# A change to a kernel

A Trainium2 kernel in raw Bass. Each change is traced through the code before it is run; then its result is given, and at the end why.

## The inputs

From the reference program:

~~~python
D_MODEL = 1024
BATCH = 1
SEQ = 512
DEPTH = 1
D_MIX = D_MODEL
SB_HEAD_DIM = 64
D_SB = D_MIX // 2
SB_HEADS = D_SB // SB_HEAD_DIM
BLOCK_Q = 128
D_LRU = D_MIX // 4
LRU_BLOCKS = 4
LRU_BLOCK = D_LRU // LRU_BLOCKS
LRU_CONV_WIDTH = 4
LRU_C = 8.0
D_CONF = D_MIX // 4
CONF_CONV_WIDTH = 31
D_IN = 3 * D_SB + 2 * D_LRU + 2 * D_CONF
N_GROUPS = 4
EXPERTS_PER_GROUP = 8
N_EXPERTS = N_GROUPS * EXPERTS_PER_GROUP
TOP_K_FINE = 2
D_EXPERT = D_MODEL // 2
MOE_BLOCK = 256
EPS = 1e-6
CTX_LEN = 256
GRID_W = 64
MIX_W = D_MODEL
F_W = MIX_W // 2
F_GROUPS = 4
F_GROUP_W = F_W // F_GROUPS
DN_W = MIX_W - F_W
DN_HEADS = 4
DK = DN_W // DN_HEADS
DV = DN_W // DN_HEADS
QK_W = DN_HEADS * DK
V_W = DN_HEADS * DV
CONV_CH = 2 * QK_W + V_W
W_IN = F_W + CONV_CH + V_W + 4 * DN_HEADS
CONV_K = 3
CHUNK = 64
N_EXPERTS_2 = N_GROUPS * EXPERTS_PER_GROUP
TOP_K = 2
D_EXPERT_2 = D_MODEL // 2
MOE_BLOCK_2 = 128
_drawn_inputs = setup_inputs
def setup_inputs(seed=0):
    out = dict(first_inputs(seed))
    for name, value in second_inputs(seed + 1).items():
        if name != "x":
            out[name + "_2"] = value
    return out
def setup_inputs(seed=0):
    import zlib
    import numpy as np
    out = dict(_drawn_inputs(seed))
    spreads = {}
    factors = {'lru_ba': 8.0,
     'lru_bx': 6.032,
     'conf_ln_b': 3.786,
     'conf_pw_b': 2.976,
     'ctx_2': 8.0,
     'c_ctx_2': 8.0,
     'b_mod_2': 6.599,
     'norm1_g_2': 8.0,
     'onorm_g_2': 8.0,
     'norm2_g_2': 8.0,
     'b_group_2': 8.0,
     'b_router_2': 8.0,
     'final_g_2': 2.84}
    for name, (base, spread) in spreads.items():
        noise = np.random.default_rng([zlib.crc32(name.encode()), seed]).standard_normal(out[name].shape)
        drawn = base * np.exp(spread * noise) if base else spread * noise
        out[name] = jnp.asarray(drawn.astype(out[name].dtype))
    for name, factor in factors.items():
        out[name] = (out[name] * factor).astype(out[name].dtype)
    return out
~~~

## The kernel

This version passes the check below. Parts that the changes do not touch are left out, as marked.

~~~python
from contextlib import ExitStack
import concourse.bass as bass
from concourse import mybir
ALU = mybir.AluOpType
ACT = mybir.ActivationFunctionType
F32 = mybir.dt.float32
I32 = mybir.dt.int32
U32 = mybir.dt.uint32
AX = mybir.AxisListType.X
P = 128
T = 512
D = 1024
KD = D // P
TT = T // P
HD = 64
# ... lines 16 to 30 left out
RANK = [next(_rest) if r is None else r for r in RANK]
# ... lines 32 to 35 left out
LASTB = [{p: n for n, (p, _) in enumerate(b)} for b in BLOCKS]
FIRSTB = [{p: n for n, (p, _) in reversed(list(enumerate(b)))} for b in BLOCKS]
# ... lines 38 to 49 left out
PARAMS = [
    ("g1", KD), ("gq", 1), ("gk", 1), ("lcw", 2 * CW), ("lcb", 2), ("lba", 2), ("lbx", 2), ("lam", 2),
# ... lines 52 to 63 left out
MATS = ["ident", "ones", "lt", "le", "ge", "gtd", "ltd", "gtl", "ltl", "blk", "nge", "nones", "blk16"]
# ... lines 65 to 77 left out
def build(nc, a, out):
    with ExitStack() as ctx:
# ... lines 80 to 82 left out
        def S(name):
            if name not in sems:
                sems[name] = ctx.enter_context(nc.semaphore(name))
            return sems[name]
# ... lines 87 to 91 left out
        mats = sb("mats", [P, len(MATS), P])
        rw = sb("rw", [P, 2, KD, NR])
        gw = sb("gw", [P, KD, 16])
        smallf = sb("smallf", [P, 740])
        smalli = sb("smalli", [P, 144 + NOV + 1 + NE], I32)
        psum = [ctx.enter_context(nc.psum_tensor(f"bank{i}", [P, 512], F32)) for i in range(8)]
        modd = dram("modd", (2, 6 * D))
        xnd = [dram(f"xnd{m}", (T, D)) for m in range(2)]
        yd = [dram(f"yd{m}", (2 * T, D)) for m in range(2)]
        x2d = dram("x2d", (T, D))
        diag = dram("diag", (2, 16, 8, 16, 16))
        M = {n: mats[:, i, :] for i, n in enumerate(MATS)}
        def pcol(name, j=0, w=1):
            c = PCOL[name][0] + j
            return par[:, c:c + w]
# ... lines 107 to 119 left out
        eps, one, gq8, lam8, lamt = small(1), small(1), small(1), small(2), small(4)
        ssq, rstd, cs = small(4), small(4), small(2 * KD)
        mAn, mBn, mAp, mBp = small(KD), small(KD), small(KD), small(KD)
        aX, aC = small(KD), small(KD)
        mc = chunks(small(8 * KD), KD)
        MC = ["x0", "x1", "x3", "x4", "x3p", "x4p", "c0", "c1"]
# ... lines 126 to 147 left out
        for n, u in enumerate(U_MOD):
            plain[u] = cols(a["w_mod"], n)
        for n, u in enumerate(U_IN):
# ... lines 151 to 155 left out
        second = [cols(a["w_in_2"], n) for n in (2, 1, 3, 0, 4)]
        second += [a["dft"].rearrange("(c p) n -> p c n", p=P)]
        U_K, U_Q, U_V, U_FX, U_Z, U_DFT = range(U_F, U_F + 6)
        second += [None, None, None] + [cols(a["w_out_2"], n) for n in range(2)]
        U_TILES, U_OUT2 = U_F + 6, U_F + 9
        for n, v in enumerate(second):
            plain[U_F + n] = v
        U_MOE[1] = U_F + len(second)
        used_by = {}
        def unit(u, rows=KD):
            s = u % RING
            return ring[:, s * UNIT:(s + 1) * UNIT].rearrange("p (c n) -> p c n", c=rows)
# ... lines 168 to 180 left out
        def home(m, j, p):
            i = STREAM[m].index((j, p))
            rows = 4 if j == 2 else KD
            if m == 0:
                return unit(U_MOE[0] + i, rows), landed(U_MOE[0] + i)
            spot, turn = SPOT[i % NBUF], i // NBUF
            if spot < RING:
                sem, count = landed(U_MOE[1] + spot)
                return unit(U_MOE[1] + spot, rows), (sem, count + 16 * turn)
            sem, earlier = ((S("ctx_in"), 1), (S("ctx_w"), 2), (S("held"), 0))[spot - RING]
            return area(ARENA[spot - RING], 0, UNIT).rearrange("p (c n) -> p c n", c=rows), (sem, 16 * (earlier + turn + 1))
        def spent(m, j, p):
            return S("gu_done") if j < 2 else S("y_done"), BASE[m] + LASTB[m][p] + 1
        for i, (j, p) in enumerate(STREAM[0]):
# ... lines 195 to 201 left out
        far = area(2, 3712, P)
# ... lines 203 to 230 left out
        x_tok = chunks(area(1, 0, 4096), D)
        xn_tok = chunks(area(2, 0, 4096), D)
# ... lines 233 to 260 left out
        at_block = [chunks(area(5, 1536, 2 * TT * (n + 1)), n + 1) for n in NBLK]
        from_block = [chunks(area(5, 2048, 2 * TT * (n + 1)), n + 1) for n in NBLK]
        over = area(5, 0, NE * (T // CAP - 1)).rearrange("p (e j) -> p e j", e=NE)
        in_place, in_soon = (chunks(area(*at, 2 * TT * CAP), CAP) for at in ((5, 512), (4, 3072)))
# ... lines 265 to 270 stand in the diff
        hT0 = chunks(area(0, 0, 4096), T)
        wkc, wvc = (chunks(area(i, 0, 4096), 512) for i in (0, 2))
        hTc = chunks(area(3, 0, 2048), CTX)
        csq = chunks(area(3, 2048, 2048), CTX)
# ... lines 275 to 283 left out
        ZC = {i: n for n, i in enumerate((0, 1, 4, 5, 6, 7, 9, 10, 11))}
# ... lines 285 to 287 left out
        junk = area(5, 1536, D)
# ... lines 289 to 323 left out
        g2row, b2row = area(3, 0, D), area(3, 2 * D, D)
        mixt = [area(3, D + 512 * i, 512) for i in range(2)]
        def heads(ap):
            return ap.rearrange("p (h n) -> p h n", h=4)
        def hd(ap, h):
            return ap[:, P * h:P * h + P]
# ... lines 330 to 344 left out
        def _(pe):
# ... lines 346 to 350 left out
            def colsum(banks, name, mat, tiles, ready, val, n=T):
                b = banks.deal(pe, name)
                pe.wait_ge(S(ready), val)
                for i, t in enumerate(tiles):
                    mm = pe.matmul(b[:, 0:n], mat, t, start=(i == 0), stop=(i == len(tiles) - 1))
# ... lines 356 to 362 left out
            def four(banks, name, si, lhs, rhs):
                b = banks.deal(pe, f"{name}{si}")
                for h in range(4):
                    mm = pe.matmul(hd(b, h), lhs(h) if callable(lhs) else hd(lhs, h),
                                   rhs(h) if callable(rhs) else hd(rhs, h), start=True, stop=True)
# ... lines 368 to 370 left out
            def context():
# ... lines 372 to 401 left out
                for n in range(4, 12):
                    w = wkc if n < 8 else wvc
                    if n == 5:
                        b = CV.deal(pe, "cums")
                        pe.wait_ge(S("gval"), 1)
                        for t in range(TC):
                            pe.matmul(b[:, 8 * t:8 * t + 4], M["le"], gval[:, t, 0:4], start=True, stop=True)
                            pe.matmul(b[:, 8 * t + 4:8 * t + 8], M["ge"], gval[:, t, 4:8], start=True, stop=True)
# ... lines 410 to 425 left out
                for n, tiles in enumerate(pairs_c):
                    both = [(d, 2 * n + d, Zc[d], slice(P * tiles[d], P * tiles[d] + P), tiles[d]) for d in range(2)]
                    yield
                    for d, si, z, tok, tau in both:
                        four(CV, "row", si, lambda h: gval[:, tau, 4 * d + h:4 * d + h + 1].to_broadcast([P, P]),
                             lambda h: M["le"] if d == 0 else M["ge"])
# ... lines 432 to 435 left out
                    for d, si, z, tok, tau in both:
                        b = CV.deal(pe, f"DT{si}")
                        pe.wait_ge(S("dl_ready"), si + 1)
                        for h in range(4):
                            mm = pe.transpose(hd(b, h), hd(z[ZC[5]], h), M["ident"])
# ... lines 441 to 529 left out
                    used(U_MOD[n], V, f"mod{n}")
            b = C.deal(pe, "ss_x")
            pe.wait_ge(S("consts"), 3)
            for k in range(0, KD, 2):
# ... lines 534 to 540 stand in the diff
                pe.wait_ge(S("h_ready"), k + 1)
                mm = pe.matmul(b[:, :], w[:, k, 0:P], xT[:, k, :], start=(k == 0), stop=(k == KD - 1))
            mm.then_inc(V.full, 1)
            feature(V, "xr1", w, P, xT)
# ... lines 545 to 547 left out
            w = use(U_IN[4])
            for c in range(2):
                feature(C, f"cg{c}", w, 256 + P * c, xT)
            for c in range(2):
# ... lines 552 to 558 stand in the diff
                    pe.matmul(b[:, :], lbd[:, 2 * g + c, :], xconv[:, c, :], start=True, stop=True)\
                      .then_inc(C.full, 1)
            for n in range(8):
                if n == 4:
# ... lines 563 to 596 left out
            def scores(h):
# ... lines 598 to 600 left out
                r = HD * (h % 2)
                for c in (0, 1, 3, 2):
                    pe.matmul(zpart(z, c), qk[r:r + HD, 4 + h // 2, P * c:P * c + P],
                              qk[r:r + HD, h // 2, P * c:T], start=(c != 3), stop=False,
                              skip_group_check=True)
                for c in range(4):
                    mm = pe.matmul(zpart(z, c)[:, 0:P], M["ident"], far, start=False, stop=True,
# ... lines 608 to 618 left out
            def values(h):
                o = psum[6 + (h // 2) % 2]
                r = HD * (h % 2)
# ... lines 622 to 626 left out
                for c in range(4):
                    mm = pe.matmul(o[r:r + HD, P * c:T], vtok[:, c, HD * h:HD * h + HD], kpart(wb[h % 2], c),
                                   start=(c == 0), stop=(c == 3), skip_group_check=True)
                mm.then_inc(S("o_ready"), 1)
            pe.wait_ge(S("lam_neg"), 2)
# ... lines 632 to 646 left out
            def turn_tile(m, t):
                pe.wait_ge(V.free, V.at(f"out{'AB'[m]}1{t}"))
                for half in range(2):
                    b = C.deal(pe, f"turn{m}{t}{half}")
                    for j in range(4):
                        k = 4 * half + j
                        mm = pe.transpose(hd(b, j), x_tok[:, t, P * k:P * k + P], M["ident"])
# ... lines 654 to 828 left out
            def spin(bank, count):
                for _ in range(count):
                    pe.matmul(bank[:, :], M["ident"], mats[:, 0:4, :], start=True, stop=True)
            def moe(m):
# ... lines 833 to 855 left out
                if m:
# ... lines 857 to 864 left out
                    for i, name in enumerate(("rbase", "rcap")):
# ... lines 866 to 875 left out
            for t in range(TT):
                pe.wait_ge(S("rms_ready"), TT + t + 1)
                for half, banks in enumerate((C, V)):
                    b = banks.deal(pe, f"turnX{t}{half}")
                    for j in range(4):
                        k = 4 * half + j
                        mm = pe.matmul(hd(b, j), x_tok[:, t, P * k:P * k + P], diag_r[:, t, :], start=True, stop=True)
                    mm.then_inc(banks.full, 1)
            pe.wait_ge(C.free, C.at(f"turnX{TT - 1}0"))
            pe.wait_ge(V.free, V.at(f"turnX{TT - 1}1"))
            b = V.deal(pe, "gatesT0")
            for k in range(KD):
                r = 64 * (k % 2)
                mm = pe.matmul(b[r:r + 16, :], gw[:, k, :], hT0[:, k, :], start=(k < 2), stop=(k >= KD - 2),
# ... lines 890 to 904 left out
            def log_decays():
                b = V.deal(pe, "cums")
                pe.wait_ge(S("gval"), 2)
                for t in range(TT):
                    g = gval[:, TC + t]
                    pe.matmul(b[:, 8 * t:8 * t + 4], M["le"], g[:, 0:4], start=True, stop=True)
                    pe.matmul(b[:, 8 * t + 4:8 * t + 8], M["ge"], g[:, 4:8], start=True, stop=True)
# ... lines 912 to 924 left out
            def decay_rows(t):
                for d in range(2):
                    four(C, f"row{d}", t, lambda h: gval[:, TC + t, 4 * d + h:4 * d + h + 1].to_broadcast([P, P]),
                         lambda h: M["le"] if d == 0 else M["ge"])
            for i in range(16):
                if i < 12:
                    n = QKV[i]
                    w = use(U_QKV[n // 4 * 4])
                    feature(V, f"px{n}", w, P * (n % 4), hT0)
                    used(U_QKV[n // 4 * 4], V, f"px{n}")
                else:
                    feature(V, f"f{i - 12}", use(U_FX), P * (i - 12), hT0)
# ... lines 937 to 955 left out
            for g in range(4):
                feature(C, f"z{g}", use(U_Z), P * g, hT0)
# ... lines 958 to 995 left out
            def fourier(g):
# ... lines 997 to 1001 left out
                for odd, (c0, s0, s1) in enumerate(BINS):
                    for s in (2 * odd, 2 * odd + 1):
                        pe.matmul(b[:, c0:s0], AB[:, s, g, 0:P], w[:, s, 0:s0 - c0], start=(s == 0), stop=(s % 2 == 1),
# ... lines 1005 to 1043 left out
            def turn_o(i):
                b = C.deal(pe, f"ot{TORDER[i]}")
                pe.wait_ge(S("o_scaled"), i + 1)
                for h in range(4):
                    mm = pe.transpose(hd(b, h), hd(o_tok[:, TORDER[i]], h), M["ident"])
# ... lines 1049 to 1051 left out
            for n in range(2):
# ... lines 1053 to 1063 left out
                if n == 0:
# ... lines 1065 to 1069 left out
                    for i, t in enumerate(TORDER):
# ... lines 1071 to 1074 left out
                used(U_OUT2 + n, V, f"outB{n}{TORDER[-1]}")
            moe(1)
        @block.sync
        def _(sp):
# ... lines 1079 to 1085 stand in the diff
            expert_weights = [(split_weights(a["w_gate" + x], KD), split_weights(a["w_up" + x], KD),
                               split_weights(a["w_down" + x], 4)) for x in ("", "_2")]
            def load_e(m, i, e=None):
                j, p = STREAM[m][i]
# ... lines 1090 to 1092 left out
                    sp.wait_ge(*used_by[U_MOE[0] + i - RING])
                elif i >= NBUF:
                    sp.wait_ge(*spent(m, *STREAM[m][i - NBUF]))
                elif SPOT[i] < RING:
# ... lines 1097 to 1108 stand in the diff
                if plain[u] is None:
                    sp.sem_inc(landed(u)[0], 16)
                    return
# ... lines 1112 to 1117 stand in the diff
            sp.dma_start(pw, a["pw"].rearrange("(c p) n -> p c n", p=P)).then_inc(S("parts1"), 16)
            for u in range(1, 17):
                load(u)
            sp.wait_ge(V.free, V.at("mod11"))
# ... lines 1122 to 1127 left out
            for i, (v, r, j) in enumerate([(nat, 0, 0), (nat, 0, 1), (nat, 0, 3), (nat, 0, 4),
# ... lines 1129 to 1137 left out
            sp.dma_start(x_tok, a["x"].rearrange("(t p) d -> p t d", p=P)).then_inc(S("x_again"), 16)
            def experts(m):
# ... lines 1140 to 1144 left out
                for i, t in enumerate(TORDER if m else range(TT)):
# ... lines 1146 to 1158 left out
                for i in range(NBUF if m else RING, len(STREAM[m])):
# ... lines 1160 to 1163 left out
                    if m and i == NBUF:
                        for r in range(2):
                            half, at = slice(CAP * r, CAP * r + CAP), 5 * D + 512 * r
                            sp.dma_start(m5[half], modd[0:1, at:at + 512].partition_broadcast(CAP)).then_inc(S("rows"), 16)
                            sp.dma_start(b5[half], a["bmod"][:, at:at + 512].partition_broadcast(CAP)).then_inc(S("rows"), 16)
# ... lines 1169 to 1171 left out
                with nc.sync.Fori(0, (NOV + 1) // 2) as i:
                    for q in range(2):
                        with sp.If(n_over > i * 2 + q):
                            settle(sp, beyond_y, i * 2 + (q + 1))
                            e = sp.value_load(ovt[0:1, bass.ds(i * 2 + q, 1)], min_val=0, max_val=NE - 1)
                            for j, w in enumerate(expert_weights[m]):
# ... lines 1178 to 1185 left out
            load_y(0, yg2)
# ... lines 1187 to 1189 left out
            sp.dma_start(x2d.rearrange("(t p) d -> p t d", p=P), x_tok).then_inc(S("x2_out"), 16)
# ... lines 1191 to 1214 left out
            sp.dma_start(x_tok, x2d.rearrange("(t p) d -> p t d", p=P)).then_inc(S("x2_again"), 16)
            sp.dma_start(g2row, modd[0:1, 2 * D:3 * D].partition_broadcast(P)).then_inc(S("x2_again"), 16)
            sp.dma_start(b2row, a["bmod"][:, 2 * D:3 * D].partition_broadcast(P)).then_inc(S("x2_again"), 16)
# ... lines 1218 to 1222 left out
            experts(1)
            sp.wait_ge(C.free, len(C.names))
            sp.wait_ge(S("y_taken"), BASE[1] + NB[1])
# ... lines 1226 to 1236 stand in the diff
            def experts(m):
                pool.wait_ge(CV.free, CV.at(f"soon{m}"))
                pool.wait_ge(S("xn_out"), 16 * TT * (m + 1))
# ... lines 1240 to 1293 left out
            for t in range(TT):
                pool.wait_ge(S("at_raw"), t + 1)
                for d in range(2):
                    pool.tensor_tensor(heads(E[d][t]), heads(E[d][t]), bc(M["le" if d == 0 else "ge"], 1, [P, 4, P]),
                                       ALU.mult).then_inc(S("at_ready"), 1)
            pool.wait_ge(S("solved"), 1)
            for tiles in pairs[1:]:
                for d, t in enumerate(tiles):
# ... lines 1302 to 1307 left out
            for n, tiles in enumerate(pairs):
                for d in range(2):
                    def scaled(col):
                        return bc(col[:, TC + tiles[d], 4 * d:4 * d + 4], 2, [P, 4, P])
                    if n >= 2:
                        pool.wait_ge(V.full, V.at(f"O2{d}{n - 2}"))
                    pool.tensor_tensor(heads(VX[n % 2][d]), Vtok[:, tiles[d]], scaled(beta), ALU.mult)\
                        .then_inc(S("kv_scaled"), 1)
                    if n + 1 < N2:
                        pool.tensor_tensor(heads(KD_[n % 2][d]), Ktok[:, tiles[d]], scaled(kds), ALU.mult)\
# ... lines 1318 to 1320 left out
        def _(act):
            def chain(ins):
                chained[0] += 1
                ins.then_inc(S("act_chain"), 1)
                act.wait_ge(S("act_chain"), chained[0])
            chained = [0]
            A = act.activation
            def take(name, banks=C):
                act.wait_ge(banks.full, banks.at(name))
                return banks.bank(name)
# ... lines 1331 to 1335 left out
            def context():
# ... lines 1337 to 1340 left out
                take_root("ss_ctx", croot, D, n=CTX, banks=CS)
# ... lines 1342 to 1414 left out
            act.wait_ge(S("consts"), 2)
            act.preload_act_table_set(LN_EXP)
            for k in range(KD):
# ... lines 1418 to 1424 stand in the diff
            A(nega, pcol("alog", 0, 8), ACT.Exp).then_inc(S("lam_ln"), 1)
            A(cs, par[:, PCOL["cvec"][0]:PCOL["cvec"][0] + 2 * KD], ACT.Silu).then_inc(S("silu_c"), 1)
            for c in range(2):
# ... lines 1428 to 1440 left out
            def qk_root(n):
                if n >= 2:
                    act.wait_ge(S("qk_ready"), n - 1)
                take_root(f"ss_qk{n}", root[:, n % 2, :], HD)
# ... lines 1445 to 1511 left out
            def tokens(m, order):
                act.preload_act_table_set(LN_EXP)
                for t in order:
                    act.wait_ge(V.free, V.at(f"out{'AB'[m]}1{t}"))
                    chain(A(xn_tok[:, order[-1], :], x_tok[:, t, :], ACT.Square, accum_out=ssq[:, t:t + 1]))
# ... lines 1517 to 1519 left out
                    chain(A(rstd[:, t:t + 1], ssq[:, t:t + 1], ACT.Ln, bias=eps, scale=1.0 / D))
                    A(rstd[:, t:t + 1], rstd[:, t:t + 1], ACT.Exp, scale=-0.5).then_inc(S("rms_ready"), 1)
# ... lines 1522 to 1567 left out
            for t in range(TT + 1):
                if t < TT:
                    act.wait_ge(S("x2_ready"), t + 1)
                    chain(A(junk, x_tok[:, t, :], ACT.Square, accum_out=ssq[:, t:t + 1]))
                    chain(A(rstd[:, t:t + 1], ssq[:, t:t + 1], ACT.Ln, bias=eps, scale=1.0 / D))
                    chain(A(rstd[:, t:t + 1], rstd[:, t:t + 1], ACT.Exp, scale=-0.5))
                    A(diag_r[:, t, :], M["ident"], ACT.Copy, scale=rstd[:, t:t + 1]).then_inc(S("rms_ready"), 1)
                if t:
                    b = take(f"turnX{t - 1}0")
                    for k in range(4):
                        ins = A(hT0[:, k, P * (t - 1):P * t], hd(b, k), ACT.Identity, scale=aX[:, k:k + 1],
# ... lines 1579 to 1588 left out
            def decays2(t):
                for d in range(2):
                    b = take(f"row{d}{t}")
                    for h in range(4):
                        ins = A(hd(E[d][t], h), hd(b, h), ACT.Abs, bias=gcum[:, TC + t, 4 * d + h:4 * d + h + 1],
# ... lines 1594 to 1648 left out
            def o_root(i):
# ... lines 1650 to 1652 left out
                for h in range(4):
                    ins = A(hd(Gs[0][i], h), hd(o_tok[:, t], h), ACT.Square, accum_out=r[:, h:h + 1])
# ... lines 1655 to 1685 left out
            for t in range(TT):
                act.wait_ge(S("x4_ready"), t + 1)
                chain(A(yg[t][0], x_tok[:, t, :], ACT.Square, accum_out=ssq[:, t:t + 1]))
                chain(A(rstd[:, t:t + 1], ssq[:, t:t + 1], ACT.Ln, bias=eps, scale=1.0 / D))
                A(rstd[:, t:t + 1], rstd[:, t:t + 1], ACT.Exp, scale=-0.5).then_inc(S("rms4"), 1)
        @block.vector
        def _(dve):
            chained = [0]
            def chain(ins):
                chained[0] += 1
                ins.then_inc(S("dve_chain"), 1)
                dve.wait_ge(S("dve_chain"), chained[0])
            def take(name, banks=V):
                dve.wait_ge(banks.full, banks.at(name))
                return banks.bank(name)
            def own(name, banks=V):
                dve.wait_ge(banks.free, banks.at(name))
            def thin(name, n, sizes, buf):
                at = 0
                for i, size in enumerate(sizes):
# ... lines 1706 to 1710 left out
            TTo, TS, STT, CP = dve.tensor_tensor, dve.tensor_scalar, dve.scalar_tensor_tensor, dve.tensor_copy
# ... lines 1712 to 1715 left out
            def context():
# ... lines 1717 to 1723 left out
                for k in range(KD):
                    TS(hTc[:, k, :], hTc[:, k, :], aC[:, k:k + 1], mc[:, MC.index("c0"), k:k + 1], ALU.mult, ALU.add)\
# ... lines 1726 to 1735 left out
                STT(gtot[:, 0:TC], gcum[:, 0:TC], -1.0, gcum[:, 0:TC], ALU.mult, ALU.min).then_inc(S("gate_neg"), 1)
                for n in range(4, 12):
                    if n == 4:
                        dve.wait_ge(S("gate_ln"), 1)
                        chain(STT(gval[:, 0:TC], gcum[:, 0:TC], 0.0, gtot[:, 0:TC], ALU.max, ALU.add))
# ... lines 1741 to 1756 left out
                    chain(TS(coc, padc[:, 0:CTX], pcol("cw2", 9 * n + 3), None, ALU.mult))
                    chain(STT(coc, padc[:, 1:CTX + 1], pcol("cw2", 9 * n + 4), coc, ALU.mult, ALU.add))
                    STT(coc, padc[:, 2:CTX + 2], pcol("cw2", 9 * n + 5), coc, ALU.mult, ALU.add).then_inc(S("conv2x"), 1)
# ... lines 1760 to 1763 left out
                for n, tiles in enumerate(pairs_c):
                    both = [(d, 2 * n + d, {i: Zc[d][ZC[i]] for i in ZC}, tiles[d]) for d in range(2)]
# ... lines 1766 to 1769 left out
                    for d, si, z, tau in both:
                        chain(TTo(heads(z[0]), heads(take(f"row{si}", CV)[:, :]), cols4(gcum, d, tau), ALU.subtract))
                        dve.sem_inc(CV.free, 1)
                        TS(z[0], z[0], 0.0, None, ALU.max).then_inc(S("dec_arg"), 1)
# ... lines 1774 to 1841 left out
            dve.memset(one, 1.0).then_inc(S("consts"), 1)
            dve.memset(ones_now, 1.0).then_inc(S("consts"), 1)
            dve.memset(upad[:, :, 0:FW - 1], 0.0)
            chain(dve.memset(xrp[:, :, 0:CW - 1], 0.0))
# ... lines 1846 to 1856 stand in the diff
                    for g in range(4):
                        ins = CP(modv[32 * g:32 * g + 2, P * n:P * n + P], b[32 * g:32 * g + 2, 0:P])
                    ins.then_inc(V.free, 1)
            dve.wait_ge(C.free, C.at("ss_x"))
            for k in range(KD):
                STT(xT[:, k, :], xT[:, k, :], pcol("g1", k), root[:, 0, :], ALU.mult, ALU.mult)\
                    .then_inc(S("h_ready"), 1)
            dve.wait_ge(S("lam_ln"), 2)
            STT(lam8, lamt[:, 0:2], -8.0, lamt[:, 2:4], ALU.mult, ALU.add).then_inc(S("lam8"), 1)
            TS(nega, nega, -1.0, None, ALU.mult)
# ... lines 1867 to 1869 left out
            for c in range(2):
                o = xconv[:, c, :]
                chain(TS(o, xrp[:, c, 0:T], pcol("lcw", CW * c), pcol("lcb", c), ALU.mult, ALU.add))
                for j in range(1, CW):
                    ins = STT(o, xrp[:, c, j:j + T], pcol("lcw", CW * c + j), o, ALU.mult, ALU.add)
# ... lines 1875 to 1882 left out
            def taps(n0, n1):
                for n in range(n0, n1):
                    c, j = n // FW, n % FW
                    o = dwo[:, c, :]
                    if j == 0:
                        chain(TS(o, upad[:, c, 0:T], pcol("dww", FW * c), pcol("dwb", c), ALU.mult, ALU.add))
                    else:
                        ins = STT(o, upad[:, c, j:j + T], pcol("dww", FW * c + j), o, ALU.mult, ALU.add)
                        if j < FW - 1:
                            chain(ins)
                        else:
                            ins.then_inc(S("dwconv"), 1)
            def qk_norm(n):
# ... lines 1896 to 1902 stand in the diff
            chain(dve.reciprocal(ld, ld))
            STT(lt_, lt_, -2.0, ld, ALU.mult, ALU.mult).then_inc(S("lru_q"), 1)
            TTo(li, li, xconv, ALU.mult)
            at = 0
            for n, more in enumerate((0, 5, 4, 5, 7, 7, 7, 7)):
# ... lines 1908 to 1927 left out
            def y_norm(tile, ks):
                for k in ks:
                    STT(yT(k), yT(k), pcol("gout", k), tile, ALU.mult, ALU.mult).then_inc(S("outA_ready"), 1)
# ... lines 1931 to 1935 left out
            for c in range(2):
                STT(dwo[:, c, :], b[:, :], -1.0 / 256, dwo[:, c, :], ALU.mult, ALU.add).then_inc(S("ln_centred"), 1)
# ... lines 1938 to 1944 left out
            def scored(h):
# ... lines 1946 to 1949 left out
                for b, w in ((0, 512), (1, 512), (2, 256)):
                    s_ = slice(512 * b, 512 * b + w)
                    STT(spb[h % 2][:, s_], z[b][:, 0:w], 0.0, lnb[:, s_], ALU.max, ALU.add).then_inc(S("sp_raw"), 1)
# ... lines 1953 to 1969 left out
            for name, o in (("x1", aX), ("c1", aC)):
                STT(o, mc[:, MC.index(name), :], 1.0, pcol("h1n", 0, KD), ALU.add, ALU.mult)
            def normed(m, order, i):
                dve.wait_ge(S("rms_ready"), 2 * TT * m + i + 1)
                t = order[i]
                TS(xn_tok[:, t, :], x_tok[:, t, :], rstd[:, t:t + 1], None, ALU.mult).then_inc(S(f"xn{m}"), 1)
            def logit(m, order, i):
# ... lines 1977 to 1979 left out
                if m:
                    STT(lg[:, t, :], b[:, 0:NR], rstd[:, t:t + 1], pcol("rbias", 0, NR), ALU.mult, ALU.add)\
                        .then_inc(V.free, 1)
                else:
                    TS(lg[:, t, :], b[:, 0:NR], rstd[:, t:t + 1], None, ALU.mult).then_inc(V.free, 1)
            dve.wait_ge(S("x_again"), 16)
            for n in range(2):
                for t in range(TT):
                    o = x_tok[:, t, 512 * n:512 * n + 512]
# ... lines 1989 to 1993 left out
            def experts(m, order):
                gain, shift = mAp, (mBp if m else None)
                n0 = BASE[m]
                def take_y(n):
# ... lines 1998 to 2000 left out
                    STT(ys[q], Y[:, :], share[:, n:n + 1], m5, ALU.mult, ALU.mult).then_inc(S("y_taken"), 1)
                def affine_x(n):
# ... lines 2003 to 2007 left out
                    if shift is not None:
# ... lines 2009 to 2019 left out
                chain(STT(t16, oh, -100.0, bc(pcol("io4", 0, NG), 1, [P, TT, NG]), ALU.mult, ALU.add))
                chain(dve.tensor_reduce(mn, t16, AX, ALU.min))
                TS(gi, mn, 100.0, None, ALU.add)
# ... lines 2023 to 2039 left out
                chain(STT(eid, bc(gi, 2, [P, TT, 2]), float(EG), eidf, ALU.mult, ALU.add))
# ... lines 2041 to 2046 left out
                chain(TS(den, ev, 1.0, None, ALU.add))
# ... lines 2048 to 2051 left out
                if m:
                    STT(key[:, 0:NE], b[:, TT * NE:TT * NE + NE], float(NE), pcol("keyr", 0, NE), ALU.mult, ALU.add)
                    chain(STT(key[0:NE, NE:NE + 1], b[0:NE, TT * NE + NE:TT * NE + NE + 1], float(NE),
                              pcol("keyc")[0:NE], ALU.mult, ALU.add))
                    TS(by_rank[0:NE, 0:NE], key[0:NE, 0:NE], key[0:NE, NE:NE + 1], None, ALU.is_lt)\
                        .then_inc(S("compared"), 1)
                for e in range(2):
                    ins = STT(soon[:, TT * e:TT * e + TT], b[:, 0:TT * NE].rearrange("p (t n) -> p t n", n=NE)[:, :, e], 1.0,
                              pick[:, :, e], ALU.add, ALU.mult)
                chain(ins)
                chain(TS(soon, soon, -float(CAP + 1), None, ALU.add))
# ... lines 2063 to 2067 left out
                def first_slots():
                    b = take(f"soon{m}", CV)
                    TS(slots_any[:, 0:2], b[0:CAP, 0:2], NOWHERE, T - 1.0, ALU.add, ALU.min).then_inc(CV.free, 1)
# ... lines 2071 to 2073 left out
                if m:
                    b = take("order")
                    chain(CP(key[0:NE, NE + 1:NE + 2], b[0:NE, NE:NE + 1]))
                    TS(of_rank[0:NE, 0:NE], b[0:NE, 0:NE], pcol("iop")[0:NE], None, ALU.is_equal)
                    TS(of_rank[0:NE, NE:2 * NE], pcol("io32", 0, NE)[0:NE], key[0:NE, NE + 1:NE + 2], None, ALU.is_equal)\
# ... lines 2079 to 2096 left out
                if m:
                    cap = bc_row[:, NE:2 * NE]
                    chain(TS(b1, b1, float(CAP), float(CAP * NB[m]), ALU.mult, ALU.add))
# ... lines 2100 to 2103 left out
                else:
                    chain(STT(b1, b1, float(CAP), pcol("base1", 0, NE), ALU.mult, ALU.add))
                    chain(STT(sm, rk, float(CAP), bc(b1, 1, [P, TT, NE]), ALU.is_ge, ALU.mult))
# ... lines 2107 to 2119 left out
                chain(STT(place, place, -float(CAP), s12, ALU.mult, ALU.add))
# ... lines 2121 to 2130 left out
                chain(TS(ovf[0:1, 0:NOV], ovf[0:1, 0:NOV], float(NE - 1), None, ALU.min))
# ... lines 2132 to 2134 left out
                def slots():
# ... lines 2136 to 2138 left out
                    TS(slots_any[:, 2:nblk], step_[0:CAP, 2:nblk], NOWHERE, None, ALU.add).then_inc(CV.free, 1)
                def spots():
# ... lines 2141 to 2144 left out
                    TS(homes_any[:, 0:nblk], step_, 2.0, pcol("halfc"), ALU.mult, ALU.add).then_inc(CV.free, 1)
# ... lines 2146 to 2153 left out
                for n in range(NB[m]):
# ... lines 2155 to 2165 left out
                    if m and n == 1:
                        dve.wait_ge(S("rows"), 16 * 4)
# ... lines 2168 to 2177 left out
                with nc.vector.Fori(0, NOV) as i:
                    with dve.If(n_over > i):
# ... lines 2180 to 2182 left out
                        if shift is not None:
# ... lines 2184 to 2189 left out
                        if m:
                            dve.wait_ge(S("beyond_y1"), i + 3)
                            STT(ys_beyond, Y[:, :], stage_w, m5, ALU.mult, ALU.mult).then_inc(baton, 1)
# ... lines 2193 to 2196 left out
            for g, name, o in (("h2n", "x4", mAn), ("h2p", "x4p", mAp)):
                STT(o, mc[:, MC.index(name), :], 1.0, pcol(g, 0, KD), ALU.add, ALU.mult)
            CP(mBn, mc[:, MC.index("x3"), :])
            CP(mBp, mc[:, MC.index("x3p"), :]).then_inc(S("gains"), 1)
            dve.wait_ge(S("gains"), 2)
# ... lines 2202 to 2217 stand in the diff
                i_ = QKV.index(n)
                dve.wait_ge(S("root2"), i_ + 1)
                o = q2[:, n, :] if n < 4 else k2[:, n - 4, :]
                STT(o, co[i_ % 4], P ** -0.5 if n < 4 else 1.0, rootn[i_ % 2], ALU.mult, ALU.mult)\
# ... lines 2222 to 2226 left out
            for i in range(12):
                n = QKV[i]
                if i == 1:
# ... lines 2230 to 2233 left out
                    STT(gtot[:, xs_], gcum[:, xs_], -1.0, gcum[:, xs_], ALU.mult, ALU.min).then_inc(S("gate_neg"), 1)
                    dve.wait_ge(S("gate_ln"), 2)
                    chain(STT(gval[:, xs_], gcum[:, xs_], 0.0, gtot[:, xs_], ALU.max, ALU.add))
# ... lines 2237 to 2243 left out
                chain(TS(o8, pad[:, 0:8, 0:64], pcol("cw2", 9 * n), None, ALU.mult))
                for j in range(1, 9):
                    ins = STT(o8, pad[:, j // 3:j // 3 + 8, j % 3:j % 3 + 64], pcol("cw2", 9 * n + j), o8,
# ... lines 2247 to 2262 left out
                if 7 <= i <= 10:
                    t = i - 7
                    b = take(f"kk{t}")
                    for d in range(2):
                        dve.wait_ge(S("dec_exp"), 4 + 2 * t + d + 1)
                        for h in range(4):
                            at = P * (4 * t + h)
                            ins = STT(Mt[d][:, at:at + P], hd(b, h), beta[:, TC + t, 4 * d + h:4 * d + h + 1],
                                      hd(E[d][t], h), ALU.mult, ALU.mult)
# ... lines 2272 to 2303 left out
            for d, t in enumerate(pairs[0]):
# ... lines 2305 to 2338 left out
            for n in range(N2):
                ahead = inverse(n + 1) if n + 1 < N2 else iter(())
                for d in range(2):
# ... lines 2342 to 2348 left out
                    if t in seen:
                        for h in range(4):
                            o = hd(o_tok[:, t], h)
                            ins = STT(o, hd(b, h), egc[:, TC + t, 4 * d + h:4 * d + h + 1], o, ALU.mult, ALU.add)
# ... lines 2353 to 2388 left out
            for n in range(2):
                for i, t in enumerate(TORDER):
                    o = x_tok[:, t, 512 * n:512 * n + 512]
                    chain(TTo(mixt[i % 2], take(f"outB{n}{t}")[:, :], g2row[:, 512 * n:512 * n + 512], ALU.mult))
                    TTo(o, mixt[i % 2], o, ALU.add).then_inc(V.free, 1)
                    if n and i == TT - 2:
                        logit(1, TORDER, 0)
            for i in range(TT - 1):
# ... lines 2397 to 2417 stand in the diff
    same = p // 16 == f // 16
    m = {
        "ident": p == f, "ones": p == p + 0 * f, "lt": p < f, "le": p <= f, "ge": p >= f,
        "gtd": (p > f) & same, "ltd": (p < f) & same, "gtl": (p > f) & ~same, "ltl": (p < f) & ~same,
        "blk16": same,
        "blk": p // HD == f // HD, "nge": -1.0 * (p >= f), "nones": -1.0 + 0 * (p + f),
# ... lines 2424 to 2439 left out
def kernel(**inputs):
# ... lines 2441 to 2449 left out
    def rows(v):
# ... lines 2451 to 2453 left out
    parts = {
        "g1": nat(i["norm1_g"][0]), "gq": np.tile(i["q_norm_g"][0], 2)[:, None],
# ... lines 2456 to 2464 left out
        "rbias": rows(np.concatenate([i["b_group_2"][0], i["b_router_2"][0]])),
        "dtb": rows(i["dt_bias_2"][0]), "alog": rows(i["a_log_2"][0]),
        "io32": rows(np.arange(NE, dtype=f32)), "base0": rows(CAP * np.arange(NE, dtype=f32)),
        "base1": rows(CAP * (NE - 1 - np.arange(NE, dtype=f32))), "io4": rows(np.arange(NG, dtype=f32)),
        "io15": rows(np.arange(NOV, dtype=f32)),
        "tokg": np.tile(np.arange(T, dtype=f32).reshape(TT, P), (2, 1)).T - NOWHERE,
        "toks": np.arange(2 * T, dtype=f32).reshape(2 * TT, P).T - NOWHERE, "slot0": rows(CAP * np.arange(max(NBLK) + 1, dtype=f32)),
        "io64": rows(np.arange(CAP, dtype=f32) - CAP),
# ... lines 2473 to 2480 left out
    parts.update(keyr=rows(ahead), keyc=down_rows(ahead), iop=down_rows(by_e),
                 rbase=down_rows([CAP * FIRSTB[1][p] for p in at_rank]),
                 rcap=down_rows([CAP * (2 if p in TWICE_AT else 1) for p in at_rank]))
    b_mod = i["b_mod_2"][0].reshape(6, D)
# ... lines 2485 to 2489 left out
    for g, w in enumerate((i["lru_wa"][0], i["lru_wx"][0])):
        for n in range(4):
            r = HD * (n % 2)
            lbd[r:r + HD, 2 * g + n // 2, r:r + HD] = w[n]
# ... lines 2494 to 2497 left out
    arrays = {
        "par": np.concatenate([parts[n] for n, _ in PARAMS], axis=1),
        "mats": square_matrices(), "csc": chan, "dft": pos, "lbd": lbd.reshape(P, -1),
# ... lines 2501 to 2507 left out
        "fg": i["final_g_2"][None, :],
# ... lines 2509 to 2513 left out
    out = nc.dram_tensor("out", (T, D), F32, kind="ExternalOutput").ap()
    build(nc, aps, out)
    r = run_bass_kernel_spmd(nc, [{f"in_{n}": v for n, v in arrays.items()}], core_ids=[0])
    return r.results[0]["out"].reshape(1, T, D)
~~~

## The check

Each version is built for the chip and then run in the instruction-level simulator with its race detector on. The run must end, and the outputs must be finite and agree with the reference within bounds. A version can fail by a data race, a semaphore race, a deadlock, NaN or inf, wrong values, a read of memory that it has not written, or a refusal by the build. The simulator fills memory that was never written with NaN and refuses most reads of bytes that still belong to an earlier tile.

## Change 1, to the kernel above

~~~diff
--- before.py
+++ after.py
@@ -265,6 +265,7 @@
         place, soon = route(2 * TT), route(2 * TT)
         steps_ = route(max(NBLK))
         ovc = area(4, 3584, NOV * NE)[0:1].rearrange("p (i e) -> p i e", e=NE)
+        PARTS = [(0, 0, D), (1, 0, D), (2, 0, D), (3, 0, D // 2), (3, D // 2, D)]
         yg = [[area(2 - 2 * (t // 2), 2048 * (t % 2) + 1024 * k, 1024) for k in range(2)] for t in range(TT)]
         share_at = chunks(area(5, 1024, 2 * TT * NBLK[1]), NBLK[1])
         m5, b5, fgrow = area(5, 2560, 512), area(5, 3072, 512), area(3, D, D)
@@ -534,7 +535,6 @@
                 pe.wait_ge(S("sq_pairs"), k // 2 + 1)
                 mm = pe.matmul(b[:, :], ones_now, sq8[:, k, :], start=(k == 0), stop=(k == KD - 2))
             mm.then_inc(C.full, 1)
-            pe.wait_ge(S("params"), 16 * 2)
             w = use(U_IN[3])
             b = V.deal(pe, "xr0")
             for k in range(KD):
@@ -552,7 +552,7 @@
                 feature(V, f"cv{c}", w, P * c, xT)
             used(U_IN[4], V, "cv1")
             pe.wait_ge(S("xconv"), 2)
-            pe.wait_ge(S("parts1"), 16 * 4)
+            pe.wait_ge(S("parts1"), 16 * 5)
             for c in range(2):
                 for g in range(2):
                     b = C.deal(pe, f"lru{c}{g}")
@@ -1079,7 +1079,6 @@
             x_cols = a["xT"].rearrange("(c p) t -> p c t", p=P)
             for j in range(TT):
                 sp.dma_start(xT[:, 2 * j:2 * j + 2], x_cols[:, 2 * j:2 * j + 2]).then_inc(S(f"y_in{j}"), 16)
-            sp.dma_start(mats[:, :, :], a["mats"].rearrange("p (n f) -> p n f", f=P)).then_inc(S("params"), 16)
             sp.dma_start(par[:, :], a["par"]).then_inc(S("params"), 16)
             def split_weights(w, chunks_):
                 return w.rearrange("e (p c) n -> e p c n", c=chunks_)
@@ -1097,12 +1096,10 @@
                     sp.wait_ge(*used_by[U_MOE[1] + SPOT[i] - RING])
                 src = w[p] if e is None else w[bass.ds(e, 1)].rearrange("e p c n -> (e p) c n")
                 sp.dma_start(dst, src).then_inc(sem, 16)
-            def load_y(m, tiles, second=None):
+            def load_y(m, tiles):
                 for t in range(TT):
                     for k in range(2):
                         sp.dma_start(tiles[t][k], yd[m][T * k + P * t:T * k + P * t + P, :]).then_inc(S(f"y_in{t}"), 16)
-                    if second and t == 0:
-                        second()
             def load(u):
                 if u >= RING:
                     sp.wait_ge(*used_by[u - RING])
@@ -1112,6 +1109,7 @@
                 rows = plain[u].shape[1]
                 sp.dma_start(unit(u, rows), plain[u]).then_inc(landed(u)[0], 16)
             load(0)
+            sp.dma_start(mats[:, :, :], a["mats"].rearrange("p (n f) -> p n f", f=P)).then_inc(S("parts1"), 16)
             sp.dma_start(lbd, a["lbd"].rearrange("p (c n) -> p c n", c=4)).then_inc(S("parts1"), 16)
             sp.dma_start(rw[:, :, :, :], a["rw"].rearrange("p (m c n) -> p m c n", m=2, c=KD)).then_inc(S("parts1"), 16)
             sp.dma_start(gw[:, :, :], a["gw"].rearrange("p (c n) -> p c n", c=KD)).then_inc(S("parts1"), 16)
@@ -1226,11 +1224,12 @@
             for q in range(2):
                 sp.wait_ge(S(f"stored{q}"), 16 * ((BASE[1] + NB[1]) // 2))
             sp.wait_ge(S("yd_done"), 2)
-            load_y(1, yg, lambda: sp.dma_start(fgrow, a["fg"].partition_broadcast(P)).then_inc(S("rows"), 16))
-            for t in range(TT):
-                sp.wait_ge(S("out_ready"), t + 1)
-                sp.dma_start(out[P * t:P * t + P, :], yg[t][1]).then_inc(S(f"out{t % 2}"), 16)
-            sp.wait_ge(S("out0"), 16 * 2)
+            load_y(1, yg)
+            sp.dma_start(fgrow, a["fg"].partition_broadcast(P)).then_inc(S("rows"), 16)
+            for i, (t, c0, c1) in enumerate(PARTS):
+                sp.wait_ge(S("out_ready"), i + 1)
+                sp.dma_start(out[P * t:P * t + P, c0:c1], yg[t][1][:, c0:c1]).then_inc(S(f"out{i % 2}"), 16)
+            sp.wait_ge(S("out0"), 16 * 3)
             sp.wait_ge(S("out1"), 16 * 2)
         @block.gpsimd
         def _(pool):
@@ -1418,7 +1417,7 @@
                 act.wait_ge(S(f"y_in{k // 2}"), 16)
                 A(sq8[:, k, :], xT[:, k, :], ACT.Square).then_inc(S("sq_x"), 1)
             take_root("ss_x", root[:, 0, :], D)
-            act.wait_ge(S("params"), 16 * 2)
+            act.wait_ge(S("params"), 16)
             act.wait_ge(S("lam_neg"), 1)
             chain(A(lamt[:, 0:2], lamt[:, 0:2], ACT.Exp))
             A(lamt[:, 0:2], lamt[:, 0:2], ACT.Ln, bias=one).then_inc(S("lam_ln"), 1)
@@ -1846,11 +1845,10 @@
             for k in range(0, KD, 2):
                 dve.wait_ge(S("sq_x"), k + 2)
                 TTo(sq8[:, k, :], sq8[:, k, :], sq8[:, k + 1, :], ALU.add).then_inc(S("sq_pairs"), 1)
-            dve.wait_ge(S("params"), 16 * 2)
+            dve.wait_ge(S("params"), 16)
             STT(lamt[:, 0:2], pcol("lam", 0, 2), -1.0, pcol("lam", 0, 2), ALU.mult, ALU.min).then_inc(S("lam_neg"), 1)
             TS(lamt[:, 2:4], pcol("lam", 0, 2), 0.0, 8.0, ALU.min, ALU.mult)
-            chain(TS(gq8, pcol("gq"), HD ** -0.5, None, ALU.mult))
-            TS(far, M["ge"], -1e9, None, ALU.mult).then_inc(S("lam_neg"), 1)
+            TS(gq8, pcol("gq"), HD ** -0.5, None, ALU.mult)
             def modulation(n0, n1):
                 for n in range(n0, n1):
                     b = take(f"mod{n}")
@@ -1896,7 +1894,8 @@
                 dve.wait_ge(C.free, C.at(f"ss_qk{n}"))
                 STT(qk[:, n, :], qk[:, n, :], gq8 if n < 4 else pcol("gk"), root[:, n % 2, :], ALU.mult, ALU.mult)\
                     .then_inc(S("qk_ready"), 1)
-            dve.wait_ge(S("parts1"), 16 * 4)
+            dve.wait_ge(S("parts1"), 16 * 5)
+            TS(far, M["ge"], -1e9, None, ALU.mult).then_inc(S("lam_neg"), 1)
             TTo(rw[:, 0], rw[:, 0], bc(pcol("g2n", 0, KD), 2, [P, KD, NR]), ALU.mult)
             dve.wait_ge(S("lru_ta"), 2)
             chain(TS(ld, lt_, -1.0, 1.0, ALU.mult, ALU.add))
@@ -2202,16 +2201,16 @@
             dve.wait_ge(S("y_done"), NB[0])
             dve.memset(pad2[0], 0.0)
             dve.memset(pad2[1], 0.0)
-            for t in range(TT + 1):
+            for t in range(TT + 2):
                 if t < TT:
                     dve.wait_ge(S(f"y_in{t}"), 16 + 32)
                     o = x_tok[:, t, :]
                     chain(STT(o, yg2[t][0], w12[:, t:t + 1], o, ALU.mult, ALU.add))
                     STT(o, yg2[t][1], w12[:, TT + t:TT + t + 1], o, ALU.mult, ALU.add).then_inc(S("x2_ready"), 1)
-                if t:
-                    b = take(f"turnX{t - 1}1")
+                if t >= 2:
+                    b = take(f"turnX{t - 2}1")
                     for k in range(4, KD):
-                        ins = TS(hT0[:, k, P * (t - 1):P * t], hd(b, k - 4), aX[:, k:k + 1],
+                        ins = TS(hT0[:, k, P * (t - 2):P * (t - 1)], hd(b, k - 4), aX[:, k:k + 1],
                                  mc[:, MC.index("x0"), k:k + 1], ALU.mult, ALU.add)
                     ins.then_inc(V.free, 1)
             def norm2(n):
@@ -2397,21 +2396,16 @@
                 normed(1, TORDER, i)
             dve.sem_inc(S("gains"), 1)
             experts(1, TORDER)
-            for t in range(TT + 1):
-                if t < TT:
-                    dve.wait_ge(S(f"y_in{t}"), 16 + 64)
-                    o = x_tok[:, t, :]
-                    for y in yg[t]:
-                        ins = TTo(o, o, y, ALU.add)
-                        if y is yg[t][0]:
-                            chain(ins)
-                    ins.then_inc(S("x4_ready"), 1)
-                if t:
-                    if t == 1:
-                        dve.wait_ge(S("rows"), 16 * 5)
-                    dve.wait_ge(S("rms4"), t)
-                    STT(yg[t - 1][1], x_tok[:, t - 1, :], rstd[:, t - 1:t], fgrow, ALU.mult, ALU.mult)\
-                        .then_inc(S("out_ready"), 1)
+            for t in range(TT):
+                dve.wait_ge(S(f"y_in{t}"), 16 + 64)
+                o = x_tok[:, t, :]
+                chain(TTo(o, o, yg[t][0], ALU.add))
+                TTo(o, o, yg[t][1], ALU.add).then_inc(S("x4_ready"), 1)
+            dve.wait_ge(S("rows"), 16 * 5)
+            for t, c0, c1 in PARTS:
+                dve.wait_ge(S("rms4"), t + 1)
+                STT(yg[t][1][:, c0:c1], x_tok[:, t, c0:c1], rstd[:, t:t + 1], fgrow[:, c0:c1], ALU.mult, ALU.mult)\
+                    .then_inc(S("out_ready"), 1)
 def square_matrices():
     import numpy as np
     p, f = np.arange(P)[:, None], np.arange(P)[None, :]
~~~

### Trace

1. Hunks in order.
- `PARTS`: five entries, the last token tile split into two column halves.
- PE: the `params` wait of 32 before `xr0` goes, and the `parts1` wait before the `lru` matmuls becomes 80.
- SP: the `mats` DMA moves from `params` to `parts1`, after `load(0)`. `load_y` loses its callback, `fgrow` is loaded after it, and the output stores follow `PARTS`, with final waits `out0` 48 and `out1` 32.
- ACT: `params` wait 32 becomes 16.
- DVE head: `params` 32 becomes 16, the `gq8` write loses `chain`, and the `far` write leaves this place.
- DVE later: the `parts1` wait is 80, then `far` is written with the `lam_neg` increment.
- DVE x2 loop: `turnX` is consumed two trips late instead of one.
- DVE tail: all sums come first, then five scaled parts.

2. Semaphore totals. `params` now receives one 16, from `par`, and the printed waits ask for 16. `parts1` receives `mats`, `lbd`, `rw`, `gw` and `pw`, which is 80, and both printed waits ask for 80. The Trainium skill says that only the full count means all DMA data has landed; with every DMA of the semaphore included, 80 is that full count. Any further wait in unprinted lines cannot be checked.

3. Does anything read `mats` before `parts1` reaches 80? On PE, `ss_x` uses `ones_now`, and `xr0`, `xr1`, `cg` and `cv` use ring weights and `xT`. The printed `M[...]` reads of the main stream (`scores`, `turn_tile`, `cums` and others) come after the `lru` wait of 80. `xT` scaling needs `g1` from `par`; DVE waits `params` 16 first, and PE waits `h_ready`. On DVE the first printed use is `far`, right after its own wait. ACT's `diag_r` and Pool's mask use `M` much later, behind results that PE and DVE produced after the wait. This closes.

4. Does the moved `far` still reach `scores`? `lam_neg` gets 1 from the first STT and 2 from `far`. ACT asks for 1 before touching `lamt[:, 0:2]`; PE asks for 2 at `pe.wait_ge(S("lam_neg"), 2)`, before the scores. Both increments come from DVE in queue order, so no other increment can meet the wait. Before the move, `far` had to survive in its area from the head onward; the later write shortens that life. On the way to it DVE needs convolution inputs and PE work that stands before the `lam_neg` wait of 2, so the printed lines show no cycle.

5. What did the removed `chain` order? Old DVE sequence: STT writes `lamt[:, 0:2]`; `TS(lamt[:, 2:4], ...)` writes columns 2 and 3 with no increment; `chain(TS(gq8, ...))` increments `dve_chain` and makes DVE wait for it. Since that wait covered an instruction behind the `lamt[:, 2:4]` write on the same queue, it settled that write too. The new sequence has neither increment nor wait on these two TS instructions, and the `far` increment that followed them is gone as well.

6. First reader of `gq8`: `qk_norm`, for n below 4, as a pointer scalar. Before it stands `chain(TS(o, xrp[:, c, 0:T], ...))` of the convolution, whose wait sits behind the `gq8` write in queue order. `gq8` closes.

7. First reader of `lamt[:, 2:4]`: `STT(lam8, lamt[:, 0:2], -8.0, lamt[:, 2:4], ALU.mult, ALU.add)`. Printed instructions between writer and reader: `TS(gq8)`, the definition of `modulation` (no call), `dve.wait_ge(C.free, C.at("ss_x"))`, eight xT STTs with `h_ready`, `dve.wait_ge(S("lam_ln"), 2)`. Does either wait imply that the writer finished?
- `ss_x` is freed by ACT after PE's sum over `sq_pairs`; those increments precede the `lamt` write.
- `lam_ln` 1 comes from ACT's Ln, after `lam_neg` 1. That increment belongs to the STT before `TS(lamt[:, 2:4])`, so it does not cover it. `lam_ln` 2 is ACT's `nega` Exp, next in order, with no further DVE condition.
- `h_ready` is awaited by PE, whose `xr0` matmuls do not feed `lam_ln`.

So no semaphore path leads from the write of columns 2 and 3 to their read.

8. Can queue order or distance stand in for it? The Trainium skill says the DVE drain does not make a same-engine read-after-write safe, and that a semaphore wait is the ordering. It also measures that one intervening DVE op removes the stale read, and nine ops stand here, so the number on silicon is probably right. The check counts unordered accesses, though, and the two accesses to `lamt[:, 2:4]` have nothing printed that orders them. The finding is a possible race report on every schedule.

9. x2 loop: trips 0 to 5. Trips 0 and 1 only add; trip 2 adds tile 2, then takes `turnX01`; trip 3 takes `turnX11`; trips 4 and 5 take tiles 2 and 3. Columns at t=2 are 0:128 and at t=5 are 384:512. `x2_ready` 1 to 3 depend on no `turnX`, and `turnX01` needs only `x2_ready` 1, so the wait in trip 2 closes no cycle. Four increments of `V.free`, as before; no hang.

10. Tail. y sums: the first TTo is chained, the second increments `x4_ready`; ACT squares into `yg[t][0]` after that, so the read of it is done. Parts wait for `rms4` 1, 2, 3, 4, 4, each behind `x4_ready`, so `x_tok` and `rstd` are ordered. `rows` reaches 64 from the m5/b5 loads plus 16 for `fgrow`, which is 80. `yg[3][1]` is written in halves 0:512 and 512:1024, disjoint from the first half's store. `out0` takes i = 0, 2, 4 for 48; `out1` takes i = 1, 3 for 32. This closes.

11. Weighing: counts, indices and the late `turnX` close. The one open place is `lamt[:, 2:4]` into `lam8`, which lost the only wait behind its write. A data race report is the forecast; the remaining doubt is whether the detector accepts in-order distance on one engine.

Verdict before the run: it fails with a data race (chance of passing: 33 in 100).

### Result

The version failed with a data race.

~~~text
RaceCondition: Single-core race (core 0)
READ(smallf) without proper synchronization with prior op WRITE(smallf) which is DVE instruction #11, but this READ is only synchronized with DVE instructions through #10.
Prior Instruction I-10109 : DVE TensorScalarPtr out=[dt.float32@smallf_set+7:[[740, 128], [1, 2]]] in=[dt.float32@par_set+24:[[687, 128], [1, 2]], 0, 8] op0=AluOpType.min reverse0=False op1=AluOpType.mult reverse1=False apply_transpose=False is_tensor_scalar_addr=False is_scalar_tensor_tensor=False is_tensor_tensor_scan=False negate_second_output=False 
Current Instruction I-10121 : DVE TensorScalarPtr wait:S[lam_ln]>=2 out=[dt.float32@smallf_set+3:[[740, 128], [1, 2]]] in=[dt.float32@smallf_set+5:[[740, 128], [1, 2]], -8, dt.float32@smallf_set+7:[[740, 128], [1, 2]]] op0=AluOpType.mult reverse0=False op1=AluOpType.add reverse1=False apply_transpose=False is_tensor_scalar_addr=False is_scalar_tensor_tensor=True is_tensor_tensor_scan=False negate_second_output=False  update:S[lam8]++1
~~~

## Trying a fix

Steps 5 and 7 found it: `TS(lamt[:, 2:4], ...)` is the prior write, DVE instruction #11 at `smallf_set+7`. The `lam8` STT reads it behind `lam_ln` 2, which reaches only #10, the STT that increments `lam_neg`. The lost `chain` on `gq8` must return.

~~~diff
--- before.py
+++ after.py
@@ -1849,5 +1849,5 @@
             STT(lamt[:, 0:2], pcol("lam", 0, 2), -1.0, pcol("lam", 0, 2), ALU.mult, ALU.min).then_inc(S("lam_neg"), 1)
             TS(lamt[:, 2:4], pcol("lam", 0, 2), 0.0, 8.0, ALU.min, ALU.mult)
-            TS(gq8, pcol("gq"), HD ** -0.5, None, ALU.mult)
+            chain(TS(gq8, pcol("gq"), HD ** -0.5, None, ALU.mult))
             def modulation(n0, n1):
                 for n in range(n0, n1):
~~~

The `dve_chain` wait again stands behind both the `lamt[:, 2:4]` and `gq8` writes, as in the passing version, so both later reads are ordered. It needs only `params` at 16, and `chain` counts its own increments, so no total elsewhere moves. The moved `far`, the late `turnX` and the split stores stay. The remaining risk is a second fault hidden behind this one, most likely an early read of `mats` in lines left out; printed lines show none. Chance of passing: 86 in 100.

The patched version passed the check.

The run bears out that the restored wait orders the `lamt[:, 2:4]` write before its read, and no second fault shows. It does not test the wait's use for `gq8`, whose read the convolution's `chain` orders in both versions (step 6). The patched version was not run on a chip. The patch cures the fault. It takes back only the removal of that one `chain`, so DVE waits there again. "The lost `chain` on `gq8` must return" is too strong: a `chain` around `TS(lamt[:, 2:4], ...)` would also order the read. No hunk was tested alone.

## Why change 1 failed

The deciding rule, from the message, is that DVE program order is not synchronization; before the change the `gq8` wait covered the write in front of it. The Trainium skill's Vector page says the drain does not make a same-engine read-after-write safe, and measured that one intervening DVE op removes the stale read. Here `gq8` and eight `xT` operations intervene, so harm on a chip is unlikely but not established; not run.

The trace in hindsight. Steps 5 and 7 decided it. The result settles step 11's doubt "whether the detector accepts in-order distance on one engine": it does not, at nine operations. Steps 2, 3 and 4 rest partly on left-out lines; the patched version shares those hunks and passed.

To carry over. When a `chain`, or an increment that something waits for, is removed from a Vector or Scalar instruction, check that instruction and each earlier one on its queue: later accesses to the bytes they read or wrote may have relied on that wait. An increment of an earlier instruction's own helps only where the later access is ordered behind a wait that covers it.
